# A change to a kernel

A Trainium2 kernel in raw Bass. Each change is traced through the code before it is run; then its result is given, and at the end why.

## The inputs

From the reference program:

~~~python
D_MODEL = 1024
BATCH = 1
SEQ = 128
DEPTH = 2
DEC_BATCH = 1
DEC_SEQ = 512
PAST_LEN = 256
GRID_W = 64
N_MIXERS = 2
N_GLA_LAYERS = (DEPTH + 1) // 2
N_DIFF_LAYERS = DEPTH // 2
GLA_HEADS = 4
GLA_DK = D_MODEL // 2 // GLA_HEADS
GLA_DV = D_MODEL // GLA_HEADS
GLA_HK = GLA_HEADS * GLA_DK
GLA_HV = GLA_HEADS * GLA_DV
GLA_RANK = 16
GLA_TAU = 16.0
GLA_CHUNK = 64
DIFF_HEADS = 8
DIFF_DH = D_MODEL // DIFF_HEADS // 2
DIFF_DV = 2 * DIFF_DH
ROPE_THETA = 10000.0
Q_BLOCK = 128
D_FF = (((8 * D_MODEL + 2) // 3 + 255) // 256) * 256
EPS = 1e-6
kernel_name = 'hybrid_gla_diffattn_diffusion_step'
_drawn_inputs = setup_inputs
def setup_inputs(seed: int = 0) -> dict:
    key = jax.random.key(seed)
    ks = iter(jax.random.split(key, 40))
    f32 = jnp.float32
    def nrm(shape, scale):
        return jax.random.normal(next(ks), shape, f32) * scale
    D = D_MODEL
    NG, ND = N_GLA_LAYERS, N_DIFF_LAYERS
    return {
        'x_prompt': nrm((BATCH, SEQ, D), 1.0),
        'x_sample': nrm((DEC_BATCH, DEC_SEQ, D), 1.0),
        'state_gla_fwd': nrm((DEC_BATCH, NG, GLA_HEADS, GLA_DK, GLA_DV), 1.0),
        'state_gla_bwd': nrm((DEC_BATCH, NG, GLA_HEADS, GLA_DK, GLA_DV), 1.0),
        'cache_diff_k': nrm((DEC_BATCH, ND, PAST_LEN, DIFF_HEADS, 2, DIFF_DH), 1.0),
        'cache_diff_v': nrm((DEC_BATCH, ND, PAST_LEN, DIFF_HEADS, DIFF_DV), 1.0),
        'c': nrm((DEC_BATCH, D), 1.0),
        'c_ctx': nrm((D,), 1.0),
        'w_ada': nrm((DEPTH, D, 6 * D), 0.5 * D ** -0.5),
        'b_ada': nrm((DEPTH, 6 * D), 0.01),
        'g_mix_norm': 1.0 + nrm((DEPTH, D), 0.02),
        'g_ffn_norm': 1.0 + nrm((DEPTH, D), 0.02),
        'w_gla_in': nrm((NG, D, 2 * GLA_HK + 2 * GLA_HV), D ** -0.5),
        'w_gla_g1': nrm((NG, 2, D, GLA_RANK), D ** -0.5),
        'w_gla_g2': nrm((NG, 2, GLA_RANK, GLA_HK), GLA_RANK ** -0.5),
        'b_gla_g': nrm((NG, 2, GLA_HK), 0.1),
        'g_gla_head': 1.0 + nrm((NG, GLA_DV), 0.02),
        'w_gla_out': nrm((NG, GLA_HV, D), GLA_HV ** -0.5),
        'w_diff_qkv': nrm((ND, D, 3 * D), D ** -0.5),
        'lam_q': nrm((ND, 2, DIFF_DH), 0.1),
        'lam_k': nrm((ND, 2, DIFF_DH), 0.1),
        'g_diff_head': 1.0 + nrm((ND, DIFF_DV), 0.02),
        'w_diff_out': nrm((ND, DIFF_HEADS * DIFF_DV, D), (DIFF_HEADS * DIFF_DV) ** -0.5),
        'w_ffn_gate': nrm((DEPTH, D, D_FF), D ** -0.5),
        'w_ffn_up': nrm((DEPTH, D, D_FF), D ** -0.5),
        'w_ffn_down': nrm((DEPTH, D_FF, D), D_FF ** -0.5),
        'g_final': 1.0 + nrm((D,), 0.02),
    }
def setup_inputs(seed=0):
    import zlib
    import numpy as np
    out = dict(_drawn_inputs(seed))
    spreads = {}
    factors = {'state_gla_fwd': 8.0,
     'state_gla_bwd': 8.0,
     'g_ffn_norm': 7.358,
     'g_gla_head': 8.0,
     'lam_k': 7.208,
     'g_diff_head': 64.0,
     'g_final': 7.78,
     'cache_diff_k': 3.278}
    for name, (base, spread) in spreads.items():
        noise = np.random.default_rng([zlib.crc32(name.encode()), seed]).standard_normal(out[name].shape)
        drawn = base * np.exp(spread * noise) if base else spread * noise
        out[name] = __import__('jax').numpy.asarray(drawn.astype(out[name].dtype))
    for name, factor in factors.items():
        out[name] = (out[name] * factor).astype(out[name].dtype)
    return out
~~~

## The kernel

This version passes the check below. Parts that the changes do not touch are left out, as marked.

~~~python
import math
from contextlib import ExitStack
import concourse.bass as bass
from concourse import mybir
F32 = mybir.dt.float32
F32R = mybir.dt.float32r
ALU = mybir.AluOpType
ACT = mybir.ActivationFunctionType
AX_X = mybir.AxisListType.X
P = 128
D = 1024
KD = D // P
NS, NP = 512, 128
T = NS + NP
NT = T // P
TW = T + 4
HALF = T // 2
EPS = 1e-6
# ... lines 19 to 23 left out
SCH = NS // CH
AH, DH = 8, 64
PAST = 256
KT = (PAST + T) // P
SK = PAST + NS
# ... lines 29 to 46 left out
def program(nc, x_prompt, x_sample, state_f, state_b, cache_k, cache_v, c, c_ctx, w_ada, b_ada, g_mix, g_ffn,
# ... lines 48 to 50 left out
    with ctx:
# ... lines 52 to 66 left out
        def sem(name):
            return ctx.enter_context(nc.semaphore(name))
# ... lines 69 to 80 left out
        mods = keep("mods", [P, 2 * 48, 2])
        gain = keep("gain", [P, 4, 2, KD])
# ... lines 83 to 86 left out
        small = keep("small", [P, 64])
# ... lines 88 to 103 left out
        x_in = take("x_in", [P, NT, D])
# ... lines 105 to 115 left out
        sq_row, _ = at("sq_row", [P, D], F32, take.here[0])
        x_n = [take(f"x_n{s}", [P, T]) for s in range(2)]
        h_f = [take(f"h_f{s}", [P, T]) for s in range(2)]
# ... lines 119 to 129 left out
        v_tok = take("v_tok", [P, NT, DV])
# ... lines 131 to 134 left out
        k_end = take("k_end", [P, 2, NT, DK])
# ... lines 136 to 140 left out
        o_tok = take("o_tok", [P, NT, DV])
# ... lines 142 to 165 left out
        stat = take("stat", [P, NT, 10])
        cos_t, sin_t = take("cos_t", [P, NS]), take("sin_t", [P, NS])
        rotated = [at(f"rotated{c}", [P, NS], F32, a_raw_at + 4 * NS * c)[0] for c in range(2)]
        roped = [at(f"roped{c}", [P, NS], F32, a_raw_at + 4 * NS * (2 + c))[0] for c in range(2)]
        def behind(unit_at, name, shape, dt=F32, skip=0):
            return at(name, shape, dt, unit_at + 4 * (KD + skip) * P)[0]
        k_past, k_new = behind(raw_at[0], "k_past", [P, 2, P]), behind(raw_at[0], "k_new", [P, P], skip=2)
        lam_in = behind(hi_at[0], "lam_in", [P, 2, 2 * DH])
        wtp = behind(hi_at[1], "wtp", [P, P])
        take = carve(0)
        y_tok = take("y_tok", [P, NT, D])
        take = carve(43 * KB)
        y_t = [take(f"y_t{s}", [P, T]) for s in range(2)]
        acc = [psum(f"acc{s}", [P, 2, 512]) for s in range(2)]
        work = psum("work", [P, 4, 256])
        side = psum("side", [P, 2, 512])
        spare = side[:, 0, :].rearrange("p (r n) -> p r n", r=2)
        misc = side[:, 1, :]
        work2 = work[:, :, :].rearrange("p (b r) n -> p b (r n)", b=2)
        work_t = work[:, :, :].rearrange("p r n -> p (r n)")[:, 0:T]
        raw_in = [sem(f"raw_in{s}") for s in range(2)]
        hi_ready, lo_ready = sem("hi_ready"), sem("lo_ready")
        unit_mm = sem("unit_mm")
        acc_free = [sem(f"acc_free{s}") for s in range(2)]
        a_in = [sem(f"a_in{s}") for s in range(4)]
        a_first_in = [[sem(f"a_first_in{half}{i}") for i in range(KD // 2)] for half in range(2)]
        tok_sq, tok_step, tok_root, diag_set, inv_mm = (sem("tok_sq"), sem("tok_step"), sem("tok_root"), sem("diag_set"),
                                                        sem("inv_mm"))
        gain_first = sem("gain_first")
        ada_mm, ada_row, ada_t, ada_mod = sem("ada_mm"), sem("ada_row"), sem("ada_t"), sem("ada_mod")
        gain_ready = sem("gain_ready")
        const_in, row_in, x_land, gla_in_sem = sem("const_in"), sem("row_in"), sem("x_land"), sem("gla_in")
        g1_in = sem("g1_in")
        ones_set, zero_set = sem("ones_set"), sem("zero_set")
        cond_zero, pick_ready = sem("cond_zero"), sem("pick_ready")
        rows_t, vecs_ready, cond_ready = sem("rows_t"), sem("vecs_ready"), sem("cond_ready")
        x_tr, x_ready = sem("x_tr"), sem("x_ready")
        sq_ready, sq_added = sem("sq_ready"), sem("sq_added")
        ss_mm, var_ready, ln_ready, y0_ready, newton = (sem("ss_mm"), sem("var_ready"), sem("ln_ready"),
                                                        sem("y0_ready"), sem("newton"))
        h_read, sh_hi, sh_lo, silu_ready, hidf_ready = (sem("h_read"), sem("sh_hi"), sem("sh_lo"), sem("silu_ready"),
                                                        sem("hidf_ready"))
        xn_ready, hf_ready, hh_ready, h_ready = sem("xn_ready"), sem("hf_ready"), sem("hh_ready"), sem("h_ready")
        oh_ready, ol_ready = sem("oh_ready"), sem("ol_ready")
        hidh_ready, hidl_ready = sem("hidh_ready"), sem("hidl_ready")
        g1h, g1l, g1_mm, z1_ready = sem("g1h"), sem("g1l"), sem("g1_mm"), sem("z1_ready")
        gla_mm = [sem(f"gla_mm{b}") for b in range(3)]
        gla_free = [sem(f"gla_free{b}") for b in range(3)]
        z_step, log_a, scanned, e_ready, qd_ready, kd_ready, dec_ready, ke_ready, st_upd, st_out = (
            [sem(f"{n}{d}") for d in range(2)] for n in ("z_step", "log_a", "scanned", "e_ready", "qd_ready", "kd_ready",
                                                         "dec_ready", "ke_ready", "st_upd", "st_out"))
        attn_ready, st_in = sem("attn_ready"), sem("st_in")
# ... lines 218 to 226 left out
        mx_done = [[sem(f"mx_done{q}{m}") for m in range(2)] for q in range(NS // P)]
        mxp_done = sem("mxp_done")
        rc_step, t_ready, w_ready = ([sem(f"{n}{q}") for q in range(NT)] for n in ("rc_step", "t_ready", "w_ready"))
# ... lines 230 to 320 left out
        def _(sp):
# ... lines 322 to 326 left out
            sp.dma_start(x_in[:, 0:NS // P, :], x_sample[0].rearrange("(t p) d -> p t d", p=P)).then_inc(x_land, 16)
            sp.dma_start(x_in[:, NS // P, :], x_prompt[0]).then_inc(x_land, 16)
# ... lines 329 to 384 left out
            def head_load(h, j):
                if h < AH:
                    load(*head_unit(h, j), cols(w_qkv0, slice(j * D + h * P, j * D + (h + 1) * P)))
                elif j < 2:
                    load(DIF_OUT, j, cols(w_dout0, slice(j * P, (j + 1) * P)))
            def rotation(h, c):
# ... lines 391 to 393 left out
                for g in range(4):
                    sp.dma_start(rotated[c][g * 32:(g + 1) * 32, :], src[(g ^ 1) * 32:((g ^ 1) + 1) * 32, 0:NS])\
# ... lines 396 to 403 left out
                head_load(h + 1, 2)
            with sp.Fori(1, KD // 2) as i:
                for s in range(2):
                    load(DIF_OUT + i, s, cols(w_dout0, bass.ds(i * 2 * P + s * P, P)))
            sp.wait_ge(v_out, 16 * AH)
            sp.wait_ge(k_out, 16 * AH)
            ffn(1)
            for k in range(KD):
                sp.wait_ge(y_copied, 2 * k + 2)
                sp.dma_start(y_sample[0].rearrange("(t p) d -> p t d", p=P)[:, :, k * P:(k + 1) * P],
                             y_tok[:, 0:NS // P, k * P:(k + 1) * P]).then_inc(y_out, 16)
                sp.dma_start(y_prompt[0][:, k * P:(k + 1) * P], y_tok[:, NS // P, k * P:(k + 1) * P])\
                    .then_inc(y_out, 16)
            sp.wait_ge(y_out, 16 * 2 * KD)
        @block.gpsimd
        def _(pool):
            def ada_block(b):
                layer = b // AB
                wl = w_ada[layer].rearrange("(k p) n -> p k n", p=P)
                for q in range(4):
                    pool.wait_ge(ada_mm, 4 * b + (q - 3 if b > 4 else 0))
# ... lines 425 to 430 stand in the diff
            def state_stores(h):
                for d, dst in ((0, new_f), (1, new_b)):
                    pool.wait_ge(*kv_step(h, d, 7))
                    pool.dma_start(dst[0, 0, h], state[:, d, 8, :]).then_inc(st_out[d], 16)
            for h in range(GH):
                ada_block(ada_of(h, 0))
                if h == 0:
                    pool.wait_ge(ada_mod, 4)
                else:
                    state_stores(h - 1)
                    pool.wait_ge(*gla_done(h - 1, "Oa"))
                state_loads(h)
                ada_block(ada_of(h, 1))
                ada_block(ada_of(h, 2))
            ada_block(ADA_TAIL)
            state_stores(GH - 1)
            for b in range(ADA_TAIL + 1, ADA_NORM2 + 1):
                ada_block(b)
            pool.wait_ge(unit_mm, unit(DIF_IN, 0))
            for dst, a in ((cos_t, 4 * P + T), (sin_t, 4 * P + T + NS)):
                pool.dma_start(dst[:, :], consts[:, a:a + dst.shape[1]]).then_inc(dif_in, 16)
# ... lines 452 to 488 left out
        def _(pe):
# ... lines 490 to 575 left out
            def x_turn(k):
                if k >= 2:
                    pe.wait_ge(x_ready, k - 1)
                for t in range(NT):
                    mm = pe.transpose(acc[k % 2][:, t // 4, (t % 4) * P:(t % 4 + 1) * P],
                                      x_in[:, t, k * P:(k + 1) * P], ident[:, :])
                mm.then_inc(x_tr, 1)
            def ada_first(half, i):
                if i == 0 and half == 0:
                    pe.wait_ge(cond_ready, 1)
                    pe.wait_ge(vecs_ready, 2)
                if i == 0 and half == 1:
                    pe.wait_ge(ada_row, 2)
                pe.wait_ge(a_first_in[half][i], 32)
                for j in range(2):
                    for v in range(2):
                        strip = 2 * j + v
                        mm = pe.matmul(misc[strip * CG:(strip + 1) * CG, :], cond_at(2 * i + j, 0),
                                       a_first(half, i)[:, j, v, :], start=(i == 0), stop=(i == KD // 2 - 1),
                                       skip_group_check=True)
                if i == KD // 2 - 1:
                    mm.then_inc(ada_mm, 8)
# ... lines 598 to 606 stand in the diff
                mm = pe.matmul(work_t[:, t * P:(t + 1) * P], ones[:, :], sq_acc[:, t * P:(t + 1) * P], start=True, stop=True)
            mm.then_inc(inv_mm, 1)
            turn_first(0)
            def gla_begin(h, name):
                b, n, _ = gla_place[name, h]
                if n:
                    pe.wait_ge(gla_free[b], n)
                elif b == 0:
                    pe.wait_ge(xn_ready, KD)
                return bufs[b]
            def gates(h):
                if not gla_live(h):
                    return
                outs = [gla_begin(h, f"Z{d}") for d in range(2)]
                for s in range(2):
                    for d in range(2):
                        rows = slice(2 * RANK * d, 2 * RANK * (d + 1))
                        mm = pe.matmul(outs[d][:, s * 512:s * 512 + HALF], g2[rows, d, h * DK:(h + 1) * DK],
                                       z1[rows, s * HALF:(s + 1) * HALF], start=True, stop=True)
                        if s == 1:
                            mm.then_inc(gla_done(h, f"Z{d}")[0], 1)
            def five(h, name, pieces):
                out = gla_begin(h, name)
                for t in range(NT):
                    mm = pe.transpose(out[:, t * P:(t + 1) * P], pieces(t), ident[:, :])
                mm.then_inc(gla_done(h, name)[0], 1)
            def scores(h, d):
# ... lines 634 to 638 left out
                for t in range(NT):
# ... lines 640 to 688 left out
                pe.wait_ge(o_scaled, h + 1)
                five(h, f"OT{j}", lambda t: o_tok[:, t, j * P:(j + 1) * P])
            def gla_ada(h, j):
                if not gla_live(h):
                    return
                ada_sums(ada_of(h, j), gla_begin(h, f"AD{j}")).then_inc(ada_mm, 4)
            def gla_unit(h, u, a, b):
                if not gla_live(h) or (h == 0 and u == 0):
                    return
                pair, slot = 3 * h + u // 2, u % 2
                if a == 0:
                    pe.wait_ge(lo_ready, unit(pair, slot) + 1)
                    pe.wait_ge(acc_free[1 - slot], pair + slot)
                for k in range(a, b):
                    mm = tile_products(slot, k, KD, h_hi_k, h_lo_k, acc[0])
                    if k == KD - 1:
                        mm.then_inc(unit_mm, 1)
            def gate_products(k):
                for n, (w, a) in enumerate(((g1_hi, h_hi), (g1_hi, h_lo), (g1_lo, h_hi))):
                    for s in range(2):
# ... lines 709 to 720 stand in the diff
                    for g in range(k):
                        gate_products(g)
                if k >= KD // 2 - 1:
                    mm = gate_products(k)
            head_q.then_inc(unit_mm, 1)
            mm.then_inc(g1_mm, 1)
            pe.wait_ge(z1_ready, 1)
            pe.wait_ge(gla_in_sem, 16 * 4)
            def gla_period(p):
                gla_ada(p - 1, 2)
                gla_unit(p, 0, 0, 6)
                gates(p)
                gla_unit(p, 0, 6, 8)
                outputs(p - 1, 0)
                gla_unit(p, 1, 0, 8)
                outputs(p - 1, 1)
                gla_unit(p, 2, 0, 8)
                gla_ada(p, 0)
                gla_unit(p, 3, 0, 2)
                v_turn(p, 0)
# ... lines 741 to 801 left out
            def ffn(layer, n, beside=None, blocks=({}, {})):
                for half in range(2):
# ... lines 804 to 807 left out
                    if half == 0:
                        pe.wait_ge(sh_lo, LATE[n] + 1)
                        up(0, ({6: [lambda: sum_squares(n)]},
                               {2: [lambda: ada_block(beside)], 6: [lambda: ada_turn(beside)]} if beside else {}),
                           lambda k: pe.wait_ge(h_ready, KD * n + k + 1))
# ... lines 813 to 881 left out
            def v_turn(h):
# ... lines 883 to 886 left out
                turn(h, "VT", [v_f[:, t * P:(t + 1) * P] for t in range(NT)])
            def k_turn(h):
# ... lines 889 to 893 left out
                turn(h, "KC", [k_past[:, t, :] for t in range(2)] + [k_f[:, NS:T]])
# ... lines 895 to 916 left out
            def prompt_logits(h):
# ... lines 918 to 922 left out
                map_products(h, [out[:, m, 0:P] for m in range(2)], slice(NS, T), slice(SK, SK + P))\
# ... lines 924 to 982 left out
            gemm_both(DIF_IN, lambda k: pe.wait_ge(h_ready, KD * 2 + k + 1))
# ... lines 984 to 994 left out
            for k in range(KD):
# ... lines 996 to 998 left out
                for t in range(NT):
# ... lines 1000 to 1003 left out
        def _(act):
# ... lines 1005 to 1011 left out
                if k == 0:
                    if n > 1:
                        act.wait_ge(ss_mm, n - 1)
                    act.activation(sq_acc[:, :], x[:, k, :], ACT.Square).then_inc(sq_ready, 1)
                else:
                    if k >= 3:
                        act.wait_ge(sq_added, added_before(n) + k - 2)
                    act.activation(sq[k % 2][:, :], x[:, k, :], ACT.Square).then_inc(sq_ready, 1)
            def norm_inv_sqrt(m, n):
                act.wait_ge(var_ready, n)
                inv_sqrt(m, var[:, :], rstd[:, :])
            def inv_sqrt(m, v, y):
                act.activation(y, v, ACT.Ln).then_inc(ln_ready, 1)
                act.wait_ge(ln_ready, m + 1)
                act.activation(y, y, ACT.Exp, scale=-0.5).then_inc(y0_ready, 1)
            def modulate(n, a=0, b=KD):
                l, part = n // 2, n % 2
                act.wait_ge(*((gain_first, 2) if n == 0 and a == 0 else (gain_ready, 2 * (n + 1))))
                for k in range(a, b):
                    sh = l * 48 + (3 * part) * 8 + k
                    act.wait_ge(xn_ready, KD * WHOLE[n] + k + 1)
                    if k >= 2:
# ... lines 1034 to 1041 stand in the diff
                if not ada_ends(b):
                    return
                act.wait_ge(ada_mm, 4 * b + 4)
                act.activation(a_row[:, :], misc, ACT.Copy).then_inc(ada_row, b + 1 - ada_group(b)[0])
            act.wait_ge(vecs_ready, 2)
            act.wait_ge(cond_zero, 1)
            act.activation(cond[:, :, CW], vecs[:, C_S:C_S + KD], ACT.Silu)
            act.activation(cond[:, :, CW + 1], vecs[:, C_P:C_P + KD], ACT.Silu).then_inc(cond_ready, 1)
            act.wait_ge(x_land, 32)
            for t in range(NT):
                if t:
                    act.wait_ge(tok_sq, t)
                act.activation(sq_row[:, :], x_in[:, t, :], ACT.Square, accum_out=small[:, 40 + t:41 + t]).then_inc(tok_sq, 1)
            act.wait_ge(tok_step, 1)
            act.activation(small[:, 50:50 + NT], small[:, 45:45 + NT], ACT.Sqrt).then_inc(tok_root, 1)
            split_hi(0, 0)
            modulate(0, 0, KD // 2)
            act.wait_ge(g1_in, 16 * 2)
            for i in range(2):
                op = act.activation(g1_hi[:, :, 2 * RANK * i:2 * RANK * (i + 1)], g1_raw[:, :, :], ACT.Copy)
            op.then_inc(g1h, 1)
            modulate(0, KD // 2, KD)
# ... lines 1064 to 1069 left out
            def gate_read(h, d):
# ... lines 1071 to 1077 left out
                act.activation(za[d][:, :].rearrange("p (s n) -> p s n", s=2), src, ACT.Identity,
                               bias=vecs[:, bias_col(h, d)]).then_inc(gla_freed(h, f"Z{d}")[0], 1)
# ... lines 1080 to 1088 left out
            def gate_exp(h, d):
# ... lines 1090 to 1092 left out
                act.activation(zb[d][:, :], zb[d][:, :], ACT.Exp, scale=-1.0).then_inc(z_step[d], 1)
            def gate_log(h, d):
# ... lines 1095 to 1097 left out
                act.activation(zb[d][:, :], zb[d][:, :], ACT.Ln, bias=1.0).then_inc(z_step[d], 1)
            def decays(h, d):
# ... lines 1100 to 1102 left out
                act.activation(za[d][:, :], zb[d][:, :], ACT.Exp, scale=1.0 / TAU).then_inc(e_ready[d], 1)
                act.activation(zb[d][:, :], zb[d][:, :], ACT.Exp, scale=-1.0 / TAU).then_inc(e_ready[d], 1)
# ... lines 1105 to 1152 left out
            def o_squares(h, part):
# ... lines 1154 to 1156 left out
                for t in (range(4) if part == 0 else (4,)):
                    if NT * h + t:
                        act.wait_ge(o_sq, NT * h + t)
                    act.activation(sq_dump[:, :], o_tok[:, t, :], ACT.Square, accum_out=small[:, t:t + 1])\
                        .then_inc(o_sq, 1)
            def o_log(h):
# ... lines 1163 to 1165 left out
                act.activation(small[:, 16:16 + NT], small[:, 8:8 + NT], ACT.Ln).then_inc(on_act, 1)
            def o_exp(h):
# ... lines 1168 to 1170 left out
                act.activation(small[:, 16:16 + NT], small[:, 16:16 + NT], ACT.Exp, scale=-0.5).then_inc(on_act, 1)
# ... lines 1172 to 1207 left out
            def scaled_hi(n, k, first):
# ... lines 1209 to 1214 left out
                act.activation(h_hi[:, k, 0:NS], x[:, k, 0:NS], ACT.Copy, scale=gain[:, n, 0, k:k + 1])
                act.activation(h_hi[:, k, NS:T], x[:, k, NS:T], ACT.Copy, scale=gain[:, n, 1, k:k + 1]).then_inc(hh_ready, 1)
            def projection(first, n, begun=False):
# ... lines 1218 to 1227 left out
                act.wait_ge(gain_ready, 2 * (n + 1))
                sh = n // 2 * 48 + 24
                act.activation(h_hi[:, :, T:T + 2], mods[:, sh:sh + KD, :], ACT.Copy).then_inc(sh_hi, 1)
# ... lines 1231 to 1237 left out
            def ffn(layer, n, m, last_split, beside=None, blocks=({}, {})):
                for half in range(2):
                    first = FFN[layer] + half * FHALF
                    done = HT * (2 * layer + half)
                    def up(i, last, before=None, after=None):
# ... lines 1243 to 1248 left out
                        for a, b, v in ((0, NS, 0), (NS, T, 1)):
                            op = act.activation(silu_g[:, a:b], gate_n[:, a:b], ACT.Silu, bias=shift_w[:, 0, v:v + 1])
# ... lines 1251 to 1258 left out
                    if half == 0:
# ... lines 1260 to 1262 left out
                        def power():
                            act.wait_ge(ln_ready, m + 1)
                            act.activation(rstd[:, :], rstd[:, :], ACT.Exp, scale=-0.5).then_inc(y0_ready, 1)
# ... lines 1266 to 1298 left out
            act.activation(small[:, 34:36], small[:, 32:34], ACT.Exp).then_inc(lam_step, 1)
# ... lines 1300 to 1307 left out
            def unit_read(h, j):
# ... lines 1309 to 1321 left out
                act.activation(dst[:, :].rearrange("p (s n) -> p s n", s=2), src[:, :, 0:HALF], ACT.Copy,
                               scale=-DH ** -0.5 if j == 0 else 1.0).then_inc(acc_free[slot], 1)
# ... lines 1324 to 1346 left out
            def exps(h, q, m):
# ... lines 1348 to 1356 left out
                free(act.activation((w_map, p1)[m][q % 2][:, :], bufs[buf_of(h, name)][:, 0:SK], ACT.Exp,
                                    bias=stat[:, q, m:m + 1], scale=-1.0, accum_out=stat[:, q, 4 + m:5 + m]), h, name)
            def prompt_exps(h):
# ... lines 1360 to 1365 left out
                for m in range(2):
                    op = act.activation((w_mapp, p1p)[m][:, :], buf2[buf_of(h, "SP")][:, m, 0:P], ACT.Exp,
                                        bias=stat[:, 4, m:m + 1], scale=-1.0, accum_out=stat[:, 4, 4 + m:5 + m])
                free(op, h, "SP")
            def scaled(h, q):
# ... lines 1371 to 1374 left out
                act.activation(w[:, :], w[:, :], ACT.Copy, scale=stat[:, q, 6:7]).then_inc(t_ready[q], 1)
# ... lines 1376 to 1387 left out
            def o_read(h, pp):
# ... lines 1389 to 1394 left out
                if pp:
                    op = act.activation(o_f[:, NS:T], out[:, 512:512 + P], ACT.Copy)
# ... lines 1397 to 1408 left out
            def o_exp(h):
# ... lines 1410 to 1412 left out
                act.activation(o_inv[:, :], o_inv[:, :], ACT.Exp, scale=-0.5).then_inc(y0_ready, 1)
# ... lines 1414 to 1469 left out
            for k in range(KD):
                act.wait_ge(y_mm, k + 1)
                act.activation(y_tok[:, 0:NS // P, k * P:(k + 1) * P],
                               acc[k % 2][:, 0, :].rearrange("p (t n) -> p t n", n=P), ACT.Copy).then_inc(y_copied, 1)
                act.activation(y_tok[:, NS // P, k * P:(k + 1) * P], acc[k % 2][:, 1, 0:P], ACT.Copy)\
                    .then_inc(y_copied, 1)
        @block.vector
        def _(dve):
# ... lines 1478 to 1481 left out
            def add_squares(n, k):
# ... lines 1483 to 1487 left out
                dve.tensor_tensor(sq_acc[:, :], sq_acc[:, :], sq[k % 2][:, :], ALU.add).then_inc(sq_added, 1)
            def variance(n, v):
                dve.wait_ge(ss_mm, n)
                dve.tensor_scalar(v.rearrange("p (s n) -> p s n", s=2), work2[:, :, 0:HALF], 1.0 / D, EPS,
                                  ALU.mult, ALU.add).then_inc(var_ready, 1)
            def newton_step(m, v, y, t):
                dve.wait_ge(y0_ready, m + 1)
                dve.scalar_tensor_tensor(out=t, in0=y, scalar=-0.5, in1=y, op0=ALU.mult, op1=ALU.mult)\
                    .then_inc(newton, 1)
                dve.wait_ge(newton, 3 * m + 1)
                dve.tensor_tensor(t, t, v, ALU.mult).then_inc(newton, 1)
                dve.wait_ge(newton, 3 * m + 2)
                dve.scalar_tensor_tensor(out=y, in0=t, scalar=1.5, in1=y, op0=ALU.add, op1=ALU.mult)\
                    .then_inc(newton, 1)
            def mods_ready(blocks):
                dve.wait_ge(ada_mod, blocks)
            def gains(n, a=0, b=KD):
                l, part = n // 2, n % 2
                sc = l * 48 + (3 * part + 1) * 8
                g0 = (G_MIX, G_FFN)[part] + l * KD
                mods_ready(AB * l + (4, 10)[part] - (2 if b < KD else 0))
                for v in range(2):
                    dve.scalar_tensor_tensor(out=gain[:, n, v, a:b], in0=mods[:, sc + a:sc + b, v], scalar=1.0,
                                             in1=vecs[:, g0 + a:g0 + b], op0=ALU.add, op1=ALU.mult)\
                        .then_inc(gain_ready if b == KD else gain_first, 1)
            def x_norm(n, m, k):
                if n == 0:
                    dve.wait_ge(inv_mm, 1)
                else:
                    dve.wait_ge(newton, 3 * m + 3)
                if k >= 2:
                    dve.wait_ge(hf_ready, 2 * (KD * WHOLE[n] + k - 1))
                dve.tensor_tensor(x_n[k % 2][:, :], x[:, k, :], rstd[:, :] if n else work_t, ALU.mult).then_inc(xn_ready, 1)
            def h_low(n, k):
                dve.wait_ge(hh_ready, KD * n + k + 1)
                dve.tensor_tensor(h_lo[:, k, 0:T], h_f[k % 2][:, :], h_hi[:, k, 0:T].bitcast(F32), ALU.subtract)\
                    .then_inc(h_ready, 1)
            def modulate(n, m, begun=0):
                for k in range(KD + 1):
                    if begun <= k < KD:
                        x_norm(n, m, k)
                    if k >= 1:
                        h_low(n, k - 1)
            def ada_mods(b):
                if not ada_ends(b):
                    return
                lo, hi = ada_group(b)
                n = hi + 1 - lo
                dve.wait_ge(ada_t, hi + 1)
                src = gla_buf(GH - 1, "AT") if b == ADA_TAIL else misc
                dve.tensor_tensor(mods[:, 4 * lo:4 * hi + 4, :].rearrange("p (b j) v -> p b j v", j=4),
                                  src[:, 0:8 * n].rearrange("p (j b v) -> p b j v", j=4, v=2),
                                  mod_bias[:, 4 * lo:4 * hi + 4].rearrange("p (b j) -> p b j", j=4).unsqueeze(3)
                                  .to_broadcast([P, n, 4, 2]), ALU.add).then_inc(ada_mod, n)
            dve.memset(cond[:, :, :], 0.0).then_inc(cond_zero, 1)
            dve.memset(ones[:, :], 1.0).then_inc(ones_set, 1)
# ... lines 1544 to 1560 stand in the diff
            dve.scalar_tensor_tensor(out=t5, in0=y5, scalar=-0.5, in1=y5, op0=ALU.mult, op1=ALU.mult).then_inc(tok_step, 1)
            dve.wait_ge(tok_step, 3)
            dve.tensor_tensor(t5, t5, v5, ALU.mult).then_inc(tok_step, 1)
            dve.wait_ge(tok_step, 4)
            dve.scalar_tensor_tensor(out=y5, in0=t5, scalar=1.5, in1=y5, op0=ALU.add, op1=ALU.mult).then_inc(tok_step, 1)
            dve.wait_ge(tok_step, 5)
            for t in range(NT):
                op = dve.tensor_scalar(sq_acc[:, t * P:(t + 1) * P], ident[:, :], small[:, 50 + t:51 + t], None, ALU.mult)
            op.then_inc(diag_set, 1)
            def first_rows(half):
                dve.wait_ge(ada_mm, 8 * half + 8)
                if half:
                    dve.wait_ge(ada_t, 2)
                dve.tensor_copy(a_row[:, :], misc).then_inc(ada_row, 2)
            def first_mods(half):
                dve.wait_ge(ada_t, 2 * half + 2)
                dve.tensor_tensor(mods[:, 0:16, :].rearrange("p (v h j) s -> p v h j s", v=2, h=2)[:, :, half],
                                  side[:, 0, 16 * half:16 * half + 16].rearrange("p (j v s) -> p v j s", j=4, v=2),
                                  mod_bias[:, 0:16].rearrange("p (v h j) -> p v h j", v=2, h=2)[:, :, half].unsqueeze(3)
                                  .to_broadcast([P, 2, 4, 2]), ALU.add).then_inc(ada_mod, 2)
                gains(0, KD // 2 * half, KD // 2 * (half + 1))
# ... lines 1582 to 1594 stand in the diff
                op = dve.tensor_tensor(g1_lo[:, :, part], g1_raw[:, :, :], g1_hi[:, :, part].bitcast(F32), ALU.subtract)
            op.then_inc(g1l, 1)
            first_mods(1)
            for k in range(KD // 2, KD):
                h_low(0, k)
                if k + 2 < KD:
                    x_norm(0, 0, k + 2)
            split_lo(0, 1)
            def log_decay(h, d):
                if not gla_live(h):
                    return
                dve.wait_ge(z_step[d], 3 * h + 3)
                dve.scalar_tensor_tensor(out=za[d][:, :], in0=za[d][:, :], scalar=0.0, in1=zb[d][:, :],
                                         op0=ALU.min, op1=ALU.subtract).then_inc(log_a[d], 1)
            def scan(h, d):
                if not gla_live(h):
                    return
                dve.wait_ge(log_a[d], h + 1)
                if h == 0:
                    dve.wait_ge(gla_in_sem, 16 * 4)
                src, dst = (za[d][:, :], zb[d][:, :]) if d == 0 else (za[d][:, ::-1], zb[d][:, ::-1])
                dve.tensor_tensor_scan(dst, chunk_mask[:, :], src, 0.0, ALU.mult, ALU.add).then_inc(scanned[d], 1)
            def q_decayed(h, d):
# ... lines 1618 to 1624 left out
                dve.scalar_tensor_tensor(out=q_d[d][:, :], in0=q_t[:, :], scalar=DK ** -0.5, in1=za[d][:, :],
                                         op0=ALU.mult, op1=ALU.mult).then_inc(qd_ready[d], 1)
            def k_decayed(h, d):
# ... lines 1628 to 1633 left out
                dve.tensor_tensor(k_d[d][:, :], k_t[:, :], zb[d][:, :], ALU.mult).then_inc(kd_ready[d], 1)
                last = za[d][:, :].rearrange("p (n c) -> p n c", c=CH)[:, :, CH - 1 if d == 0 else 0]
                dve.tensor_copy(decay[:, d, :], last).then_inc(dec_ready[d], 1)
            def k_ended(h, d):
# ... lines 1638 to 1641 left out
                dve.tensor_tensor(zb[d][:, :].rearrange("p (n c) -> p n c", c=CH),
                                  k_d[d][:, :].rearrange("p (n c) -> p n c", c=CH),
                                  decay[:, d, :].unsqueeze(2).to_broadcast([P, NCH, CH]), ALU.mult)\
                    .then_inc(ke_ready[d], 1)
            def masked(h, d):
# ... lines 1647 to 1655 left out
                dve.tensor_tensor(dst[:, :].rearrange("p (t n) -> p t n", t=NT),
                                  gla_buf(h, f"A{d}")[:, 0:T].rearrange("p (t n) -> p t n", t=NT),
                                  mask[:, d, :].unsqueeze(1).to_broadcast([P, NT, P]), ALU.mult)\
                    .then_inc(gla_freed(h, f"A{d}")[0], 1)
            def mask_sum(h):
# ... lines 1661 to 1664 left out
                dve.tensor_tensor(attn[:, :], attn[:, :], zb[1][:, :], ALU.add).then_inc(attn_ready, 1)
            def v_copy(h, j):
# ... lines 1667 to 1672 left out
                dve.tensor_copy(v_tok[:, :, j * P:(j + 1) * P],
                                gla_buf(h, f"VT{j}")[:, 0:T].rearrange("p (t n) -> p t n", t=NT))\
                    .then_inc(gla_freed(h, f"VT{j}")[0], 1)
            def states(h, name):
# ... lines 1677 to 1687 left out
                for i, (d, n) in enumerate(KV[name]):
# ... lines 1689 to 1694 left out
                    else:
                        op = dve.scalar_tensor_tensor(out=state_out(d, n), in0=before, scalar=decay[:, d, n:n + 1],
                                                      in1=src[:, kv_cols(i, n)], op0=ALU.mult, op1=ALU.add)
# ... lines 1698 to 1710 left out
            def o_variance(h):
                if not gla_live(h):
                    return
                dve.wait_ge(o_sq, NT * (h + 1))
                dve.tensor_scalar(small[:, 8:8 + NT], small[:, 0:NT], 1.0 / DV, EPS, ALU.mult, ALU.add).then_inc(on_step, 1)
            def o_norm(h):
                if not gla_live(h):
                    return
                v, y, t = small[:, 8:8 + NT], small[:, 16:16 + NT], small[:, 24:24 + NT]
                dve.wait_ge(on_act, 2 * h + 2)
                dve.scalar_tensor_tensor(out=t, in0=y, scalar=-0.5, in1=y, op0=ALU.mult, op1=ALU.mult)\
                    .then_inc(on_step, 1)
                dve.wait_ge(on_step, 4 * h + 2)
                dve.tensor_tensor(t, t, v, ALU.mult).then_inc(on_step, 1)
                dve.wait_ge(on_step, 4 * h + 3)
                dve.scalar_tensor_tensor(out=y, in0=t, scalar=1.5, in1=y, op0=ALU.add, op1=ALU.mult)\
                    .then_inc(on_step, 1)
                dve.wait_ge(on_step, 4 * h + 4)
                for tt in range(NT):
                    op = dve.tensor_scalar(o_tok[:, tt, :], o_tok[:, tt, :], small[:, 16 + tt:17 + tt], None, ALU.mult)
# ... lines 1731 to 1733 left out
            def o_gate(h, j):
# ... lines 1735 to 1740 left out
                dve.scalar_tensor_tensor(out=o_buf[:, 2 * h + j, :], in0=gla_buf(h, f"OT{j}")[:, 0:T],
                                         scalar=vecs[:, G_GH + j:G_GH + j + 1], in1=r_s[:, j, :],
                                         op0=ALU.mult, op1=ALU.mult).then_inc(gla_freed(h, f"OT{j}")[0], 1)
            def gla_ada(h, j):
# ... lines 1745 to 1751 left out
                else:
                    dve.wait_ge(*(gla_freed(h, f"AD{j - 1}") if j else gla_freed(h - 1, "AD2")))
                    op = dve.tensor_tensor(a_row[:, :], a_row[:, :], sums, ALU.add)
# ... lines 1755 to 1805 left out
            def add_to_x(pair, slot, k, part):
# ... lines 1807 to 1810 left out
                for half, lo, hi, v in ((0, 0, HALF, 0), (1, HALF, NS, 0), (1, NS, T, 1)):
                    op = dve.scalar_tensor_tensor(out=xk[:, lo:hi],
                                                  in0=acc[slot][:, half, lo - half * HALF:hi - half * HALF],
                                                  scalar=mods[:, one, v], in1=xk[:, lo:hi],
                                                  op0=ALU.mult, op1=ALU.add)
                op.then_inc(acc_free[slot], 1)
            def scaled_lo(n, k):
                dve.wait_ge(hh_ready, KD * n + k + 1)
                for a, b, v in ((0, NS, 0), (NS, T, 1)):
                    op = dve.scalar_tensor_tensor(out=h_lo[:, k, a:b], in0=x[:, k, a:b], scalar=gain[:, n, v, k:k + 1],
                                                  in1=h_hi[:, k, a:b].bitcast(F32), op0=ALU.mult, op1=ALU.subtract)
                op.then_inc(h_ready, 1)
            def projection(first, l, n, beside=None, begun=False):
# ... lines 1824 to 1827 left out
                def add(k):
                    add_to_x(first + k // 2, k % 2, k, l * 6 + 2)
                for i in range(last):
# ... lines 1831 to 1835 left out
                    for s in range(2):
                        add(2 * i + s)
# ... lines 1838 to 1840 left out
                sh = l * 48 + 24
                dve.tensor_tensor(h_lo[:, :, T:T + 2], mods[:, sh:sh + KD, :], h_hi[:, :, T:T + 2].bitcast(F32), ALU.subtract)\
                    .then_inc(sh_lo, 1)
                add(KD - 2)
# ... lines 1845 to 1848 left out
                add(KD - 1)
# ... lines 1850 to 1852 left out
            def ffn(layer, n, m, last_split, beside=None, blocks=({}, {})):
                for half in range(2):
                    first = FFN[layer] + half * FHALF
                    done = HT * (2 * layer + half)
                    def unscaled(i, slot, dst):
                        dve.wait_ge(unit_mm, unit(first + i, slot) + 1)
                        dve.tensor_copy(shift_w[:, slot, :], acc[slot][:, 1, HALF:HALF + 2])
                        dve.tensor_tensor(dst[:, :].rearrange("p (s n) -> p s n", s=2), acc[slot][:, :, 0:HALF],
                                          rstd[:, :].rearrange("p (s n) -> p s n", s=2), ALU.mult).then_inc(acc_free[slot], 1)
# ... lines 1862 to 1871 left out
                    def finish(i):
                        dve.wait_ge(acc_free[1], first + i + 1)
                        dve.wait_ge(silu_ready, done + i + 1)
                        for a, b, v in ((0, NS, 0), (NS, T, 1)):
                            op = dve.scalar_tensor_tensor(out=hid_f[:, a:b], in0=up_n[:, a:b], scalar=shift_w[:, 1, v:v + 1],
                                                          in1=silu_g[:, a:b], op0=ALU.add, op1=ALU.mult)
# ... lines 1878 to 1924 left out
            for m in range(2):
                rows = slice(m * DH, m * DH + DH // 2)
                dve.tensor_scalar(sin_t[rows, :], sin_t[rows, :], -1.0, None, ALU.mult).then_inc(sin_ready, 1)
            dve.tensor_tensor(lam_in[:, 0, :], lam_in[:, 0, :], lam_in[:, 1, :], ALU.mult).then_inc(lam_step, 1)
            dve.wait_ge(lam_step, 1)
            dve.tensor_reduce(small[:, 32:34], lam_in[:, 0, :].rearrange("p (m d) -> p m d", m=2), AX_X, ALU.add)\
                .then_inc(lam_step, 1)
            dve.tensor_scalar(small[:, 36:37], vecs[:, G_DH:G_DH + 1], 1.0 - LAM_INIT, None, ALU.mult)\
                .then_inc(lam_step, 1)
            dve.wait_ge(lam_step, 4)
            dve.scalar_tensor_tensor(out=lam_neg[:, :], in0=small[:, 35:36], scalar=LAM_INIT, in1=small[:, 34:35],
                                     op0=ALU.subtract, op1=ALU.subtract).then_inc(lam_ready, 1)
            dve.wait_ge(lam_ready, 1)
            g_dif = small[:, 36:37]
# ... lines 1939 to 1946 left out
            def rope_cos(h, c):
# ... lines 1948 to 1951 left out
                dve.tensor_tensor(roped[c][:, :], (q_f, k_f)[c][:, 0:NS], cos_t[:, :], ALU.mult).then_inc(rope_step[c], 1)
            def rope_sin(h, c):
# ... lines 1954 to 1958 left out
                dve.tensor_tensor(rotated[c][:, :], rotated[c][:, :], sin_t[:, :], ALU.mult).then_inc(rope_step[c], 1)
            def rope_add(h, c):
# ... lines 1961 to 1963 left out
                dve.tensor_tensor((q_f, k_f)[c][:, 0:NS], roped[c][:, :], rotated[c][:, :], ALU.add)\
# ... lines 1965 to 2001 left out
            def norms(h, q):
# ... lines 2003 to 2008 left out
                dve.tensor_tensor(stat[:, q, 8:9], stat[:, q, 7:8], lam_neg[:, :], ALU.mult).then_inc(rc_step[q], 1)
            def combine(h, q):
# ... lines 2011 to 2015 left out
                dve.scalar_tensor_tensor(out=w[:, :], in0=p[:, :], scalar=stat[:, q, 8:9], in1=w[:, :],
                                         op0=ALU.mult, op1=ALU.add).then_inc(w_ready[q], 1)
            def o_variance(h):
# ... lines 2019 to 2021 left out
                free(dve.tensor_scalar(o_var[:, :].rearrange("p (s n) -> p s n", s=2), buf2[buf_of(h, "SS")][:, :, 0:HALF],
                                       1.0 / (2 * DH), EPS, ALU.mult, ALU.add), h, "SS")
# ... lines 2024 to 2027 left out
            def o_scale(h):
# ... lines 2029 to 2031 left out
                dve.scalar_tensor_tensor(out=o_buf[:, h, :], in0=o_f[:, :], scalar=g_dif, in1=o_inv[:, :],
                                         op0=ALU.mult, op1=ALU.mult).then_inc(ob_ready, 1)
# ... lines 2034 to 2092 left out
            for k in range(KD):
                if k >= 2:
                    dve.wait_ge(y_mm, k - 1)
                dve.scalar_tensor_tensor(out=y_t[k % 2][:, :], in0=x[:, k, :], scalar=vecs[:, G_FIN + k:G_FIN + k + 1],
                                         in1=rstd[:, :], op0=ALU.mult, op1=ALU.mult).then_inc(y_ready, 1)
# ... lines 2098 to 2100 left out
_OUTS = [(1, NP, D), (1, NS, D), (1, 1, GH, DK, DV), (1, 1, GH, DK, DV), (1, 1, NP, AH, 2, DH), (1, 1, NP, AH, 2 * DH)]
def shape_constants():
# ... lines 2103 to 2112 left out
    tok = np.arange(NS)
# ... lines 2114 to 2134 left out
~~~

## The check

Each version is built for the chip and then run in the instruction-level simulator with its race detector on. The run must end, and the outputs must be finite and agree with the reference within bounds. A version can fail by a data race, a semaphore race, a deadlock, NaN or inf, wrong values, a read of memory that it has not written, or a refusal by the build. The simulator fills memory that was never written with NaN and refuses most reads of bytes that still belong to an earlier tile.

## Change 1, to the kernel above

~~~diff
--- before.py
+++ after.py
@@ -425,6 +425,13 @@
                     pool.dma_start(a_raw[q][:, :, :], wl[:, 2 * q:2 * q + 2, bass.ds(b % AB * 512, 512)])\
                         .then_inc(a_in[q], 16)
             pool.memset(g2[:, :, :], 0.0).then_inc(zero_set, 1)
+            for k in range(KD):
+                pool.wait_ge(*((gain_first, 2) if k < KD // 2 else (gain_ready, 2)))
+                pool.wait_ge(xn_ready, k + 1)
+                if k >= 2:
+                    pool.wait_ge(h_ready, k - 1)
+                pool.tensor_scalar(h_f[k % 2][:, NS:T], x_n[k % 2][:, NS:T], gain[:, 0, 1, k:k + 1], mods[:, k, 1:2],
+                                   ALU.mult, ALU.add).then_inc(hf_ready, 1)
             def state_loads(h):
                 pool.dma_start(state0[:, 0, :], state_f[0, 0, h]).then_inc(st_in, 16)
                 pool.dma_start(state0[:, 1, :], state_b[0, 0, h]).then_inc(st_in, 16)
@@ -598,9 +605,10 @@
             pe.wait_ge(x_land, 32)
             for k in range(KD):
                 x_turn(k)
-                if k in (2, 4, 6):
-                    ada_first(0, k // 2 - 1)
-            ada_first(0, KD // 2 - 1)
+                if k == KD - 3:
+                    ada_first(0, 0)
+            for i in range(1, KD // 2):
+                ada_first(0, i)
             pe.wait_ge(ones_set, 1)
             pe.wait_ge(diag_set, 1)
             for t in range(NT):
@@ -709,12 +717,13 @@
                         mm = pe.matmul(acc[1][0:4 * RANK, s, 0:HALF], w[:, k, :], a[:, k, s * HALF:(s + 1) * HALF],
                                        start=(k == 0 and n == 0), stop=(k == KD - 1 and n == 2))
                 return mm
+            ada_first(1, 0)
             pe.wait_ge(lo_ready, 1)
             for k in range(KD):
-                if k < KD // 2:
-                    ada_first(1, (0, 1, 2, 3)[k])
                 pe.wait_ge(h_ready, k + 1)
                 head_q = tile_products(0, k, KD, h_hi_k, h_lo_k)
+                if k < KD // 2 - 1:
+                    ada_first(1, k + 1)
                 if k == KD // 2 - 1:
                     turn_first(1)
                     pe.wait_ge(g1l, 1)
@@ -1034,8 +1043,9 @@
                         act.wait_ge(h_ready, KD * n + k - 1)
                     act.activation(h_f[k % 2][:, 0:NS], x_n[k % 2][:, 0:NS], ACT.Identity,
                                    bias=mods[:, sh, 0:1], scale=gain[:, n, 0, k:k + 1]).then_inc(hf_ready, 1)
-                    act.activation(h_f[k % 2][:, NS:T], x_n[k % 2][:, NS:T], ACT.Identity,
-                                   bias=mods[:, sh, 1:2], scale=gain[:, n, 1, k:k + 1]).then_inc(hf_ready, 1)
+                    if n:
+                        act.activation(h_f[k % 2][:, NS:T], x_n[k % 2][:, NS:T], ACT.Identity,
+                                       bias=mods[:, sh, 1:2], scale=gain[:, n, 1, k:k + 1]).then_inc(hf_ready, 1)
                     act.wait_ge(hf_ready, 2 * (KD * WHOLE[n] + k + 1))
                     act.activation(h_hi[:, k, 0:T], h_f[k % 2][:, :], ACT.Copy).then_inc(hh_ready, 1)
             def ada_rows(b):
@@ -1544,17 +1554,18 @@
             dve.wait_ge(rows_t, 2)
             dve.tensor_copy(mod_bias[:, :], misc[:, 0:96]).then_inc(vecs_ready, 1)
             dve.tensor_copy(vecs[:, :], misc[:, 128:128 + 67]).then_inc(vecs_ready, 1)
+            v5, y5, t5 = small[:, 45:45 + NT], small[:, 50:50 + NT], small[:, 55:55 + NT]
             for k in range(KD):
                 dve.wait_ge(x_tr, k + 1)
                 dve.tensor_copy(x[:, k, :], acc[k % 2][:, :, :].rearrange("p b n -> p (b n)")[:, 0:T]).then_inc(x_ready, 1)
+                if k == KD - 2:
+                    dve.wait_ge(tok_sq, NT)
+                    dve.tensor_scalar(v5, small[:, 40:40 + NT], 1.0 / D, EPS, ALU.mult, ALU.add).then_inc(tok_step, 1)
             dve.wait_ge(const_in, 16)
             dve.tensor_reduce(pick_first[:, :, :], ident[:, :].rearrange("p (i v r) -> p v r i", i=2, v=2)[:, :, 0:2, :],
                               AX_X, ALU.add)
             dve.tensor_reduce(row_pick[:, :], ident[:, :].rearrange("p (q r) -> p r q", r=CG), AX_X, ALU.add)\
                 .then_inc(pick_ready, 1)
-            v5, y5, t5 = small[:, 45:45 + NT], small[:, 50:50 + NT], small[:, 55:55 + NT]
-            dve.wait_ge(tok_sq, NT)
-            dve.tensor_scalar(v5, small[:, 40:40 + NT], 1.0 / D, EPS, ALU.mult, ALU.add).then_inc(tok_step, 1)
             dve.wait_ge(tok_root, 1)
             dve.reciprocal(y5, y5).then_inc(tok_step, 1)
             dve.wait_ge(tok_step, 2)
@@ -1582,13 +1593,12 @@
             first_rows(0)
             x_norm(0, 0, 0)
             first_mods(0)
+            x_norm(0, 0, 1)
             split_lo(0, 0)
-            x_norm(0, 0, 1)
             for k in range(KD // 2):
                 h_low(0, k)
-                if k == KD // 2 - 2:
-                    first_rows(1)
                 x_norm(0, 0, k + 2)
+            first_rows(1)
             dve.wait_ge(g1h, 1)
             for i in range(2):
                 part = slice(2 * RANK * i, 2 * RANK * (i + 1))
~~~

### Trace

1. The diff, in its order.
   - GpSimd: after the `g2` memset come eight `tensor_scalar` ops for norm 0. They read `x_n[k % 2][:, NS:T]`, `gain[:, 0, 1, k]` and `mods[:, k, 1]`, write `h_f[k % 2][:, NS:T]`, and increment `hf_ready`.
   - TensorE: `ada_first(0, i)` moves from between turns 2, 4, 6 to after turn 5, with the rest after turn 7. Bank: `misc`.
   - TensorE: `ada_first(1, 0)` moves before `wait_ge(lo_ready, 1)`; the other three follow the products of k = 0, 1, 2.
   - ScalarE: the prompt half of `modulate` runs only for `n` nonzero.
   - VectorE: the `v5` op moves into the x-copy loop at k = 6.
   - VectorE: `x_norm(0, 0, 1)` moves before `split_lo(0, 0)`, and `first_rows(1)` moves after the four-trip loop.

2. Operands of the new GpSimd op. `x_n`, `h_f`, `gain` and `mods` are all created by `take` or `keep`, not `psum`, so the Trainium skill's rule that GpSimd cannot touch PSUM is kept. Both scalars are [128, 1] columns in fp32. The arithmetic gain * x_n + shift matches the removed ACTIVATE. At norm 0, `sh` was `k`, and the new code uses `mods[:, k, 1:2]`. Columns 512 to 639 are still written, and ScalarE writes 0 to 511.

3. Are gain and shift written before they are read? For k = 0..3, `gain_first` 2 comes from `gains(0, 0, 4)`. That call is preceded by the mods write and `mods_ready`. For k = 4..7, `gain_ready` 2 comes from the second half, with its own mods. Both halves cover columns 4*half to 4*half+3 of shift and scale. Closed.

4. Can GpSimd overwrite a live `h_f`? Trip k = 2 waits `h_ready` 1, meaning `h_low(0)` has finished its read of `h_f[0]`. `h_low(0)` itself follows `hh_ready` 1, so ScalarE's read is over too. Trip 7 waits `h_ready` 6, which covers `h_low(5)`. That closes the slot reuse.

5. `hf_ready` by count. Before, ScalarE gave both increments per k. Now ScalarE gives one (a_k) and GpSimd one (p_k), so the total is 16 after norm 0 and later thresholds with `WHOLE[n]` keep their numbers. The total is right. The question is whether `hf_ready >= 2*(k+1)` still names a_k and p_k.

6. First trip. ScalarE issues a_0, then `act.wait_ge(hf_ready, 2)`, then the copy of `h_f[0][:, :]` into `h_hi`. GpSimd for k = 0 needs `gain_first` 2 and `xn_ready` 1. For k = 1 it needs `gain_first` 2 and `xn_ready` 2, with no `h_ready` wait because k < 2. VectorE issues `x_norm(0, 0, 0)`, `first_mods(0)`, `x_norm(0, 0, 1)`; `x_norm` waits on `hf_ready` only for k >= 2. Hence `xn_ready` reaches 2 without a_0. GpSimd may finish p_0 and p_1, taking `hf_ready` to 2 while a_0 is still running or not started. The wait for 2 can therefore be met by {a_0, p_0} or by {p_0, p_1}.

7. Does another wait force a_0 first? GpSimd never waits on a ScalarE increment for k = 0 or 1. Nothing among `gain_first`, `xn_ready` and `ada_mod` depends on a_0. On ScalarE the only wait between a_0 and the copy is the one on `hf_ready`. The copy reads columns 0 to 511, which a_0 writes. The Trainium skill's raw ordering account measured an accumulator output read stale by the next ScalarE op without a semaphore, so queue order does not stand in for the wait. The suspicion stays open in the fault's favour.

8. Middle trip, k = 3. Before a_3, `hf_ready` is at least 6. `x_norm(4)` is issued after `h_low(2)`, and it waits `hf_ready` 2*3 = 6. So `xn_ready` reaches 5 without a_3. GpSimd's k = 4 also needs `gain_ready` 2, and that needs `first_mods(1)`, which comes after the loop's `h_low(3)`; so this trip is closed. At k = 2 it is not: p_3 needs `xn_ready` 4, from `x_norm(3)` after `h_low(1)`, and `h_ready` 2. None needs a_2, so 4 + p_2 + p_3 = 6 meets ScalarE's wait for 6. At k = 6, p_7 needs `xn_ready` 8 and `h_ready` 6. `x_norm(7)` follows `h_low(5)` and its threshold is 12, so 14 can again be met without a_6. The ambiguity recurs. On the last trip, k = 7, no p_8 exists and 16 needs all of them.

9. `x_norm` for k = 2 waits `hf_ready` 2. It follows `h_low(0)`, hence `hh_ready` 1, whose copy had passed the same weak wait. VectorE's overwrite of `x_n[0]` still follows the a_0 read, since `hh_ready` 1 is on a ScalarE copy issued after a_0.

10. TensorE, first half. Turns 0 to 5 wait only `x_ready`. `ada_first(0, 0)` needs `cond_ready` and `vecs_ready` 2, both produced independently of the turns. `misc` was last read by the `mod_bias` and `vecs` copies, which `vecs_ready` 2 covers. Closed.

11. VectorE at k = 6 waits `tok_sq` 5. ScalarE's squares need `x_land` and `cond_zero`, not `x_ready`, so there is no cycle. `tok_step` 1 still precedes the square root and the reciprocal's 2.

12. Second half of ada. `ada_first(1, 0)` needs `ada_row` 2 from `first_rows(0)`, which is earlier on VectorE than `split_lo`. `ada_first(1, 3)` runs after `h_ready` 3. `first_rows(1)` waits `ada_mm` 16 after `x_norm(5)`, and `x_norm(5)` needs `hf_ready` 8, i.e. trip 3 only, allowed by `gain_first`. TensorE reaches `turn_first(1)` after `h_ready` 4, already issued. No cycle appears in the printed lines; `turn_first` and the loads behind `g1_in` are left out.

13. `sq_row` overlaps the start of `x_n`: 4096 bytes against 2560 per slot. VectorE waited `tok_sq` 5 before `x_norm`, and the first `h_f` byte lies at 5120, past it. Closed.

14. Weighing: the totals, operands and reuse waits hold, and no deadlock shows. The remaining fault is the shared `hf_ready`: two unordered engines increment it, and ScalarE's wait for 2 can be met by p_0 and p_1 in place of a_0. This is a property of the ordering itself, whatever the run's timing. A data race on `h_f[0][:, 0:NS]` is its consequence and would be the second candidate. The forecast is that the semaphore race is met first.

Verdict before the run: it fails with a semaphore race (chance of passing: 7 in 100).

### Result

The version failed with a semaphore race.

~~~text
SemaphoreRace: Activation (I-10006) waits for semaphore $157 hf_ready >= 2, which can be met by Activation (I-10004) (incremented it to 1), Pool (I-699) (incremented it to 2) and also by Pool (I-699) (incremented it to 2), Pool (I-702) (incremented it to 3): on hardware the wait may pass after either.
~~~

## Trying a fix

Steps 6 and 8 found this fault. Activation (I-10004) is a_0, Pool (I-699) and (I-702) are p_0 and p_1, and Activation (I-10006) waits for `hf_ready` 2. A repair can order p_k after the wait for 2k; `hh_ready` k does so, while a_k and p_k stay concurrent.

~~~diff
--- before.py
+++ after.py
@@ -429,4 +429,6 @@
                 pool.wait_ge(*((gain_first, 2) if k < KD // 2 else (gain_ready, 2)))
                 pool.wait_ge(xn_ready, k + 1)
+                if k:
+                    pool.wait_ge(hh_ready, k)
                 if k >= 2:
                     pool.wait_ge(h_ready, k - 1)
~~~

Copy k - 1 follows the wait for 2k, so p_k now follows it too, and only a_k and p_k can raise `hf_ready` from 2k to 2k + 2. The waits in `x_norm` name their increments too. No cycle arises: copy k - 1 needs only a_(k-1), p_(k-1) and their inputs. No count or space changes. The remaining risk is a second fault in the moved TensorE or VectorE lines, some of whose neighbours are left out. Chance of passing: 86 in 100.

The patched version passed the check.

The run confirms the patch in the simulator; the patched version was not run on a chip. It cures the fault: `pool.wait_ge(hh_ready, k)` puts p_k behind copy k - 1, where ScalarE's queue already puts a_k. It gives up GpSimd's run-ahead, such as p_1 beside a_0, while a_k and p_k may still overlap and the prompt half stays on GpSimd.

## Why change 1 failed

For a wait for at least a count, an increment that the wait did not count and that can stand in for one it counted is safe only when it is ordered after the wait, or after the increments that the wait counted. At k = 0, p_1 was ordered after neither: GpSimd has no `h_ready` wait for k < 2, and `x_norm(0, 0, 1)` has no `hf_ready` wait. Before the change ScalarE alone made both increments, in its own order.

A chip could be harmed (not run): if ScalarE falls behind, the copy may read `h_f` before the preceding activation lands. The Trainium skill's Vector engine page measured stale reads without a semaphore on VectorE, and on ScalarE for an accumulator output; for the plain ScalarE tensor output here the harm is inferred.

The trace in hindsight. The trace's forecast was right, and step 6 decided it. Step 8's counts hold on recount: 6 can be met without a_2, 14 without a_6, while 8 and 16 need a_3 and a_7. Step 10 is false in a detail: "Turns 0 to 5 wait only `x_ready`", but `if k >= 2` gives turns 0 and 1 no such wait. For step 9's wait in `x_norm`, `hh_ready` 1 already covers a_0, and both sets in the message hold p_0, so that 2 names a_0 and p_0. The pass of the patched version settles, for the simulator, the conclusions of steps 10 to 13, since it keeps the lines that they examine; step 12 partly rested on left-out `turn_first` and loads.

To carry over. When part of a semaphore's increments moves to another engine, list for each threshold every set of increments that can reach it, since an unchanged total does not show which instructions have finished.
